# A change to a kernel

A Trainium2 kernel in raw Bass. Each change is traced through the code before it is run; then its result is given, and at the end why.

## The inputs

From the reference program:

~~~python
D_MODEL = 1024
BATCH = 1
SEQ = 512
DEPTH = 1
HEAD_DIM = 64
H_NSA = 4
H_DIL = 6
H_SB = 6
DIL_PAIRS = ((128, 1), (512, 4), (2048, 16))
N_DIL_GROUPS = len(DIL_PAIRS)
H_PER_DIL = H_DIL // N_DIL_GROUPS
CMP_LEN = 32
CMP_STRIDE = 16
CMP_HIDDEN = 128
SEL_BLOCK = 64
SEL_TOPK = 16
WIN_NSA = 512
Q_BLOCK = 128
D_FF = 4 * D_MODEL
N_SOFTMAX_HEADS = H_NSA + H_DIL
RMS_EPS = 1e-6
NEG_INF = -1e30
FORCE_BONUS = 1e4
NSA_Q_W = H_NSA * HEAD_DIM
NSA_KV_W = 6 * HEAD_DIM
NSA_GATE_W = 3 * H_NSA
DIL_W = 3 * H_DIL * HEAD_DIM
SB_W = 3 * H_SB * HEAD_DIM
D_PROJ = NSA_Q_W + NSA_KV_W + NSA_GATE_W + DIL_W + SB_W
PROJ_SPLITS = (NSA_Q_W, NSA_Q_W + NSA_KV_W, NSA_Q_W + NSA_KV_W + NSA_GATE_W,
               NSA_Q_W + NSA_KV_W + NSA_GATE_W + DIL_W)
D_CAT = (H_NSA + H_PER_DIL + H_SB) * HEAD_DIM
DEPTH_2 = 2
CHUNK = 64
N_MIXERS = 2
RWKV_HEAD = 64
RWKV_HEADS = D_MODEL // RWKV_HEAD
DECAY_LORA = 64
AAA_LORA = 64
MV_LORA = 32
GATE_LORA = 160
GN_EPS = 64e-5
CONV_WIDTH = 31
def setup_inputs(seed=0):
    out = dict(first_inputs(seed))
    for name, value in second_inputs(seed + 1).items():
        if name != "x":
            out[name + "_2"] = value
    return out
def setup_inputs(seed=0):
    import zlib
    import numpy as np
    out = dict(_drawn_inputs(seed))
    spreads = {}
    factors = {'norm_mix': 3.493,
     'qk_gain_nsa': 8.0,
     'qk_gain_dil': 8.0,
     'cmp_pe': 2.995,
     'mem_norm_g_2': 8.0,
     'norm_xattn_g_2': 8.0,
     'rwkv_w1_2': 3.434,
     'rwkv_w2_2': 3.43,
     'rwkv_ln_g_2': 3.316,
     'rwkv_ln_b_2': 8.0,
     'conv_b_in_2': 7.59,
     'conv_dw_b_2': 4.285,
     'conv_ln_g_2': 2.875,
     'conv_ln_b_2': 8.0,
     'conv_b_out_2': 5.16}
    for name, (base, spread) in spreads.items():
        noise = np.random.default_rng([zlib.crc32(name.encode()), seed]).standard_normal(out[name].shape)
        drawn = base * np.exp(spread * noise) if base else spread * noise
        out[name] = jnp.asarray(drawn.astype(out[name].dtype))
    for name, factor in factors.items():
        out[name] = (out[name] * factor).astype(out[name].dtype)
    return out
~~~

## The kernel

This version passes the check below. Parts that the changes do not touch are left out, as marked.

~~~python
from contextlib import ExitStack
import numpy as np
import concourse.bass as bass
from concourse import mybir
F32 = mybir.dt.float32
F32R = mybir.dt.float32r
ACT = mybir.ActivationFunctionType
ALU = mybir.AluOpType
AX = mybir.AxisListType
P = 128
T = 512
D = 1024
KD = D // P
HD = 64
NB = T // P
MEM = 256
RING = 4
AHEAD = 2
N_CMP = 31
# ... lines 20 to 22 left out
T_Q, T_CMP, T_KSEL, T_KWIN, T_V, T_DQ, T_DK, T_DV, T_SQ, T_SK, T_SV = 0, 2, 3, 4, 5, 6, 9, 12, 15, 18, 21
N_PROJ = 24
V_TILES = [T_V, T_DV, T_DV + 1, T_DV + 2, T_SV, T_SV + 1, T_SV + 2]
# ... lines 26 to 31 left out
VEC_SIZES = [("norm_mix", 8), ("norm_mlp", 8), ("mem_norm", 8), ("mix0", 8), ("mix1", 8),
             ("xattn0", 8), ("xattn1", 8), ("ffn0", 8), ("ffn1", 8), ("final", 8), ("mu", 48),
             ("w0", 8), ("a0", 8), ("k_k", 8), ("k_a", 8), ("r_k", 8), ("ln_g", 8), ("ln_b", 8),
             ("cb_in", 16), ("cdw", 8 * TAPS), ("cdw_b", 8), ("cln_g", 8), ("cln_b", 8), ("cb_out", 8),
             ("fdw0", 44 * 3), ("fdw1", 44 * 3), ("gains", 6)]
VEC = {}
_at = 0
for _n, _s in VEC_SIZES:
# ... lines 40 to 47 stand in the diff
    CST[_n] = _at
    _at += _s
N_CONST = _at
N_KEEP = CST["dist"]
class Signal:
    def __init__(self, nc, name):
        self.sem = nc.alloc_semaphore(name)
        self.base = 0
    def __call__(self, n):
        return self.base + n
class Core:
    def __init__(self, nc):
        self.nc = nc
        self.signals = {}
        self.tiles = 0
        self.chunk = 0
        self.first = self.limit = 0
    def tile(self, name, shape, dtype):
        self.tiles += 1
        return self.nc.sbuf_tensor(f"{name}_{self.tiles}", shape, dtype)
    def sig(self, *names):
        for n in names:
            if n not in self.signals:
                self.signals[n] = Signal(self.nc, n)
        out = [self.signals[n] for n in names]
        return out if len(out) > 1 else out[0]
    def slots(self):
        return [self.sig(f"slot{j}_loaded") for j in range(RING)]
    def vec(self, name, i):
        c = VEC[name] + i
        return self.vecs[:, c:c + 1]
# ... lines 79 to 86 left out
def load_everything(k, a):
    loaded, made, free, used, sq, ac = k.sig("loaded", "made", "bank_free", "chunk_used", "squared", "squares_added")
    with k.tile("sq0", [P, KD, T], F32) as sqt, k.nc.Block() as block:
        @block.sync
        def _(sp):
            sp.dma_start(k.x[:, :, :], a["x"]).then_inc(loaded.sem, 16)
        @block.scalar
        def _(act):
            act.dma_start(k.vecs[:, :], a["vecs"]).then_inc(loaded.sem, 16)
            act.dma_start(k.consts[:, :], a["consts"][:, 0:N_KEEP]).then_inc(loaded.sem, 16)
            act.wait_ge(loaded.sem, loaded(48))
            for m in range(KD):
                act.activation(sqt[:, m, :], k.x[:, m, :], ACT.Square).then_inc(sq.sem, 1)
# ... lines 100 to 119 left out
    k.bias = {1e-6: k.eps[:, 0:1], 64e-6: k.eps[:, 1:2], 64e-5: k.eps[:, 2:3], 1e-5: k.eps[:, 3:4], 1.0: k.eps[:, 4:5]}
# ... lines 121 to 124 left out
def open_ring(k, stack, n_chunks):
    k.raw = stack.enter_context(k.tile("raw", [P, RING, 1024], F32))
# ... lines 127 to 132 left out
        def _(sp):
            for n in range(RING + AHEAD):
                if n >= RING:
                    sp.wait_ge(lo_r.sem, lo_r(n - RING + 1))
                sp.dma_start(k.raw[:, n % RING, :], k.wall[k.first + n]).then_inc(slots[n % RING].sem, 16)
        @block.scalar
        def _(act):
            for n in range(AHEAD):
                act.wait_ge(slots[n].sem, slots[n](16))
                act.activation(k.w.hi[:, n, :], k.raw[:, n, :], ACT.Copy).then_inc(hi_r.sem, 1)
        @block.gpsimd
        def _(g):
            for n in range(AHEAD):
                g.wait_ge(hi_r.sem, hi_r(n + 1))
                g.tensor_tensor(k.w.lo[:, n, :], k.raw[:, n, :], as_float(k.w.hi[:, n, :]), ALU.subtract
                                ).then_inc(lo_r.sem, 1)
# ... lines 149 to 161 left out
def linear(k, m_tiles, kt, src, act=None, vector=None, pool=None, width=T, feed=None, unroll=False):
# ... lines 163 to 178 left out
    with nc.Block() as block:
        @block.sync
        def _(sp):
            ahead = AHEAD + RING
            def load(i, j):
                sp.wait_ge(lo_r.sem, lo_r(i * RING + (j + 1 + AHEAD)))
                s = (j + ahead) % RING
                at = k.chunk + j + ahead
# ... lines 187 to 265 left out
        def _(e):
            if feed is not None:
                feed.vector(e)
            if vector is not None:
                for i in (range(n_groups) if unroll else passes(e, n_groups, False, False)):
                    for j in range(4):
                        vector(e, i, j)
# ... lines 273 to 283 left out
def copy_out(k, out, scale=1.0, width=T):
# ... lines 285 to 289 left out
def residual(k, kt, src, per=1, bias=None, squares=True):
    used, free, added, sq, ac = k.sig("chunk_used", "bank_free", "added", "squared", "squares_added")
    with k.tile("sqr", [P, 2, T], F32) as sqt:
# ... lines 293 to 317 left out
        linear(k, KD, kt, src, vector=vector, act=act if squares_ else None, pool=pool if squares_ else None, unroll=True)
# ... lines 319 to 322 left out
class Norm:
# ... lines 324 to 327 left out
        pe.matmul(k.ps[:, 4, :], k.ones[:, :], k.squares[:, :], start=True, stop=True).then_inc(k.sig("summed").sem, 1)
    def scalar(self, act):
        k = self.k
        summed, root, whole_r, hi = k.sig("summed", "root", "normed", "fed_hi")
# ... lines 332 to 336 left out
    def vector(self, v):
        k = self.k
        root, inverse, whole_r, hi, fed = k.sig("root", "inverse", "normed", "fed_hi", "fed")
# ... lines 340 to 376 left out
class Mix:
# ... lines 378 to 381 left out
    def scalar(self, act):
        whole_r, hi = self.k.sig("normed", "fed_hi")
        for m in range(KD):
            act.wait_ge(whole_r.sem, whole_r(m + 1))
            act.activation(self.dst.hi[:, m, :], self.xm[:, m % 4, :], ACT.Copy).then_inc(hi.sem, 1)
    def vector(self, v):
# ... lines 388 to 393 left out
        for m in range(KD):
            if m >= 4:
                v.wait_ge(fed.sem, fed(m - 3))
            v.scalar_tensor_tensor(self.xm[:, m % 4, :], self.xx[:, m, :], k.vec("mu", 8 * self.i + m), self.h[:, m, :],
                                   ALU.mult, ALU.add).then_inc(whole_r.sem, 1)
# ... lines 399 to 406 left out
def gates_of(k, h, gates_w, gates, valid):
    wgl, gs, gt, gv = k.sig("gate_w_loaded", "gate_sums", "gates_made", "gates_masked")
    with k.nc.Block() as block:
        @block.tensor
        def _(pe):
            pe.wait_ge(wgl.sem, wgl(16))
            for b in range(NB):
                for m in range(KD):
                    mm = pe.matmul(k.ps[:, 4, b * 16:b * 16 + 12], h[:, m, b * P:(b + 1) * P], gates_w[:, m, :],
                                   start=(m == 0), stop=(m == KD - 1))
            mm.then_inc(gs.sem, 1)
        @block.scalar
        def _(act):
            act.wait_ge(gs.sem, gs(1))
            act.activation(gates[:, :, :], k.ps[:, 4, 0:64].rearrange("p (b g) -> p b g", b=NB)[:, :, 0:12],
                           ACT.Sigmoid).then_inc(gt.sem, 1)
        @block.vector
        def _(v):
            v.wait_ge(gt.sem, gt(1))
            v.tensor_scalar(gates[:, 0, 0:12:3], gates[:, 0, 0:12:3], valid, None, ALU.mult).then_inc(gv.sem, 1)
    wgl.base += 16
# ... lines 428 to 515 stand in the diff
            kv = pr[:, T_CMP, :].rearrange("p (n j) -> p j n", j=16)
            for half in range(2):
# ... lines 518 to 567 stand in the diff
    for h in range(4):
        for b, key in ((0, None), (1, T_KSEL), (2, T_KWIN)):
            units.append((T_Q + h // 2, h % 2, key, (0, 64 * (b == 2)), 0, SLOPES[6 + h]))
    for j in range(2):
        for g in range(3):
            units.append((T_DQ + g, j, T_DK + g, (1 + g, 64 * j), 1 + g, SLOPES[2 * g + j]))
    U = len(units)
    sc, bi, mx, ex, wt, scaled, scaled_v, tr, pt_r, pv, oe, sm, mg = k.sig(
        "scores", "biased", "maxima", "exps", "weights", "scaled_by_pool", "scaled_by_vector", "transposed", "transposed_out", "pv_done",
        "mixer_out", "small_steps", "merged_exps")
    with k.tile("sm_p", [P, U - 4, T - P], F32) as p_even, k.tile("sm_p2", [P, 2, T], F32) as p_odd, k.tile("sm_pc", [P, 2, 4, 32], F32) as p_cmp, \
          k.tile("sm_pt", [P, 3, T], F32) as pt, \
         k.tile("sm_st", [P, 2, 6, 32], F32) as st, nc.Block() as block:
        NM, L, W, E, NMM, EL = range(6)
# ... lines 582 to 593 left out
        def _(pe):
# ... lines 595 to 603 left out
            def turn(qb, u):
# ... lines 605 to 646 left out
        def _(v):
            def bias(qb, u):
# ... lines 649 to 758 left out
def stick_breaking(k, pr, vt, cat):
# ... lines 760 to 762 left out
    z_r, chain, ln_r, sp_raw, sp_r, l_r, at_raw, at_r, o_r, oe = k.sig(
        "z_ready", "softplus_steps", "softplus_log", "softplus_raw", "softplus_ready", "log_weights", "weights_raw",
        "weights_ready", "sb_out", "sb_out_taken")
    n = len(units)
    with k.tile("sb_sp", [P, 8, T], F32) as sp_t, k.tile("sb_at", [P, 8, T], F32) as at, \
# ... lines 768 to 863 left out
        def _(g):
            def strict(t):
                return g.affine_select(t, t, [[1, P]], ALU.is_ge, 0.0, base=-1, channel_multiplier=-1)
            for u in range(-4, n):
                if u + 4 < n:
                    g.wait_ge(sp_raw.sem, sp_raw(u + 5))
                    strict(sp_t[:, (u + 4) % 8, 0:P]).then_inc(sp_r.sem, 1)
# ... lines 871 to 873 left out
                strict(at[:, u % 8, 0:P]).then_inc(at_r.sem, 1)
# ... lines 875 to 879 left out
def first_block(k, a, stop):
    nc = k.nc
    with ExitStack() as outer:
        tile = lambda st, name, *shape: st.enter_context(k.tile(name, [P, *shape], F32))
        cat = tile(outer, "cat", 6, T)
        with ExitStack() as mixers:
            pr = tile(mixers, "proj", N_PROJ, T)
            far = tile(mixers, "dist", N_CONST - N_KEEP)
            gates = tile(mixers, "gates", NB, 12)
            kc = tile(mixers, "kc", 32)
            vc = tile(mixers, "vc", 64)
            dist = far[:, 0:2048].rearrange("p (a t) -> p a t", a=4)
            dist_cmp = far[:, 2048:2048 + 128].rearrange("p (a t) -> p a t", a=4)
            with ExitStack() as st:
                h = tile(st, "h", KD, T)
                gw = tile(st, "gates_w", KD, 12)
                with ExitStack() as st2:
                    hs = Split(st2, k, "h", KD, T)
                    far_loaded = k.sig("distances_loaded")
                    out = copy_out(k, pr)
                    def act(e, i, j):
                        if isinstance(i, int) and i == 0 and j == 0:
                            e.dma_start(far[:, :], a["consts"][:, N_KEEP:N_CONST]).then_inc(far_loaded.sem, 16)
                            e.dma_start(gw[:, :, :], a["w_gate"]).then_inc(k.sig("gate_w_loaded").sem, 16)
                        out(e, i, j)
                    linear(k, N_PROJ, KD, hs, act=act, feed=Norm(k, "norm_mix", hs, h))
                gates_of_valid = far[:, 2176:2177]
                with nc.Block() as block:
                    @block.vector
                    def _(v):
# ... lines 910 to 918 stand in the diff
        split_tiles(k, cat, cs, 6)
        residual(k, 6, cs)
    if stop == 1:
        return
    mlp(k)
def split_tiles(k, whole, dst, n):
    hi, lo = k.sig("fed_hi", "fed_lo")
    with k.nc.Block() as block:
        @block.scalar
        def _(act):
            for m in range(n):
                act.activation(dst.hi[:, m, :], whole[:, m, :], ACT.Copy).then_inc(hi.sem, 1)
        @block.vector
        def _(v):
            for m in range(n):
                v.wait_ge(hi.sem, hi(m + 1))
                v.tensor_tensor(dst.lo[:, m, :], whole[:, m, :], as_float(dst.hi[:, m, :]), ALU.subtract).then_inc(lo.sem, 1)
    hi.base += n
    lo.base += n
def mlp(k):
    used, free, relued, whole_r, hi, lo = k.sig("chunk_used", "bank_free", "relued", "hidden_whole", "hidden_hi", "hidden_lo")
    half = F1 // P // 2
    with ExitStack() as st:
        hs = Split(st, k, "h", KD, T)
        h = st.enter_context(k.tile("h", [P, KD, T], F32))
        hid = Split(st, k, "hidden", half, T)
        rl = st.enter_context(k.tile("relu", [P, 2, T], F32))
        sq = st.enter_context(k.tile("relu2", [P, 2, T], F32))
        def act(e, i, j):
# ... lines 948 to 951 left out
            e.activation(dyn(hid.hi, i * 4 + j), rl[:, j % 2, :], ACT.Square).then_inc(hi.sem, 1)
        def vector(e, i, j):
            e.wait_ge(relued.sem, relued(i * 4 + (j + 1)))
            e.tensor_tensor(sq[:, j % 2, :], rl[:, j % 2, :], k.ps[:, j, :], ALU.mult).then_inc(free.sem, 1)
# ... lines 956 to 964 left out
def time_mix_inputs(k, a, r, kk, vv, inner_w, inner_a, inner_g):
    nc = k.nc
    summed, root, inverse, normed, shifted, ld, mixed, sums, inner_r, xu = k.sig(
# ... lines 968 to 973 left out
            def _(pe):
                pe.matmul(k.ps[:, 4, :], k.ones[:, :], k.squares[:, :], start=True, stop=True).then_inc(summed.sem, 1)
            @block.scalar
            def _(act):
                act.wait_ge(summed.sem, summed(1))
                act.activation(k.root[:, :], k.ps[:, 4, :], ACT.Sqrt, scale=1.0 / D, bias=k.bias[1e-6]).then_inc(root.sem, 1)
# ... lines 980 to 1000 left out
            def _(sp):
                sp.dma_start(wa[:, :, :], a["lora_a"]).then_inc(ld.sem, 16)
# ... lines 1003 to 1036 left out
def low_rank_outputs(k, a, inner_w, inner_a, sg, aa):
    ld, s2, t2 = k.sig("lora_loaded", "lora_out", "lora_taken")
    with k.tile("lora_b", [P, 2, D], F32) as wb, k.nc.Block() as block:
        @block.sync
        def _(sp):
            sp.dma_start(wb[0:64, :, :], a["lora_b"][0:64, 0:2, :]).then_inc(ld.sem, 16)
# ... lines 1043 to 1053 left out
        def _(act):
            for n, (dst, bias) in enumerate(((sg, "w0"), (aa, "a0"))):
                for m in range(KD):
                    t = n * KD + m
                    act.wait_ge(s2.sem, s2(t + 1))
                    act.activation(dst[:, m, :], k.ps[:, 4 + t % 4, :], ACT.Sigmoid, bias=k.vec(bias, m)).then_inc(t2.sem, 1)
# ... lines 1060 to 1062 left out
class Pairs:
# ... lines 1064 to 1072 left out
        self.M, self.T, self.Tt, self.U, self.Mo = sb("M", 8, T), sb("T", 8, P), sb("Tt", 8, P), sb("U", 8, P), sb("Mo", 2, 8, P)
# ... lines 1074 to 1084 left out
        cut = lambda t: t.rearrange("p (c t) -> p c t", c=NB)
# ... lines 1086 to 1155 left out
        tv, tok, tokc, pr, prm, i1, t0, yc = k.sig("vec_vector", "by_token", "by_token_taken", "products", "masked",
                                                   "single_inverse", "single_turned", "y_taken")
# ... lines 1158 to 1189 left out
        pr, prm, i0, i1 = k.sig("products", "masked", "single_coupled", "single_inverse")
# ... lines 1191 to 1194 left out
        ident = k.ident.unsqueeze(1).to_broadcast([P, 4, P])
# ... lines 1196 to 1211 left out
            def _(v):
                for t in (self.S, self.Spc):
                    v.memset(t[:, :], 0.0).then_inc(self.k.sig("made").sem, 1)
                for step in range(5):
                    self.vectors_vector(v, 0, step)
                self.products_vector(v, 0)
            @block.scalar
            def _(act):
                for step in range(4):
                    self.vectors_scalar(act, 0, step)
                self.products_scalar(act, 0)
            @block.tensor
            def _(pe):
                for step in range(2):
                    self.vectors_tensor(pe, 0, step)
                self.products_tensor(pe, 0)
            @block.gpsimd
            def _(g):
                self.vectors_pool(g, 0)
# ... lines 1231 to 1233 left out
    def pair(self, p):
# ... lines 1235 to 1238 left out
        xr, xc, hr, hc, gs, gc = k.sig("ak_v", "ak_v_taken", "h_sums", "h_taken", "g_sums", "g_taken")
# ... lines 1240 to 1246 left out
        with k.nc.Block() as block:
# ... lines 1248 to 1335 left out
            def _(act):
# ... lines 1337 to 1358 left out
                for i in range(NB):
                    act.wait_ge(yr.sem, yr(i + 1))
                    act.activation(self.r[:, p, i * P:(i + 1) * P], k.ps[:, 6 + i % 2, 0:P], ACT.Copy).then_inc(yc.sem, 1)
# ... lines 1362 to 1364 left out
            def _(v):
                if more:
                    self.vectors_vector(v, p + 1, 0)
                for l in range(1, LV + 1):
                    for b in range(2):
                        if l < LV:
                            v.wait_ge(gr.sem, gr(2 * (l - 1) + b + 1))
                            v.tensor_tensor(units(Tm, b), units(Tm, b), self.bank(1 + 3 * b), ALU.add).then_inc(tu.sem, 1)
                        v.wait_ge(gtr.sem, gtr(2 * (l - 1) + b + 1))
                        v.tensor_tensor(units(Tt, b), units(Tt, b), self.bank(2 + 3 * b), ALU.add).then_inc(ttu.sem, 1)
# ... lines 1375 to 1377 left out
                v.wait_ge(hc.sem, hc(4))
                for i in range(NB):
# ... lines 1380 to 1383 left out
                    v.tensor_tensor(self.SA[:, i % 2, :], k.ps[:, 4, 0:P], self.H[:, i, :], ALU.add).then_inc(sat.sem, 1)
                    if i < NB - 1:
                        v.wait_ge(snr.sem, snr(i + 1))
                        v.wait_ge(ss.sem, ss(2 * i + 2))
                        for hh in range(2):
                            o = slice(64 * hh, 64 * hh + 64)
                            v.scalar_tensor_tensor(self.S[o, o], k.ps[o, 5, o], sm[o, 16 + i:17 + i], self.Spc[o, o],
                                                   ALU.mult, ALU.add).then_inc(st.sem, 1)
                if more:
                    self.products_vector(v, p + 1)
        for s, c in ((mo, 12), (ur, 12), (uc, 12), (gr, 10), (gtr, 12), (tu, 10), (ttu, 12), (xr, 2), (xc, 4), (hr, 2),
                     (hc, 4), (gs, 1), (gc, 4), (sar, 4), (sat, 4), (snr, 3), (st, 8), (ss, 8), (yr, 4), (yc, 4)):
            s.base += c
        if more:
# ... lines 1398 to 1449 stand in the diff
                act.wait_ge(ce.sem, ce(m + 1))
# ... lines 1451 to 1463 stand in the diff
    with ExitStack() as outer:
        tile = lambda st, name, *shape: st.enter_context(k.tile(name, [P, *shape], F32))
        r, kk, vv = (tile(outer, n, KD, T) for n in ("r", "kk", "vv"))
        inner_g, inner_w, inner_a = tile(outer, "inner_g", 2, T), tile(outer, "inner_w", T), tile(outer, "inner_a", T)
        with ExitStack() as first:
            open_ring(k, first, 3 * KD)
# ... lines 1470 to 1486 left out
def norm_memory(k, mem):
    squared, summed, root, inverse, normed = k.sig("squared", "summed", "root", "inverse", "normed")
    with k.tile("sqm", [P, KD, MEM], F32) as sq, k.nc.Block() as block:
        @block.scalar
        def _(act):
            for m in range(KD):
                act.activation(sq[:, m, :], mem[:, m, :], ACT.Square).then_inc(squared.sem, 1)
            act.wait_ge(summed.sem, summed(1))
            act.activation(k.root[:, 0:MEM], k.ps[:, 4, 0:MEM], ACT.Sqrt, scale=1.0 / D, bias=k.bias[1e-6]
                           ).then_inc(root.sem, 1)
        @block.tensor
        def _(pe):
            for m in range(KD):
                pe.wait_ge(squared.sem, squared(m + 1))
                mm = pe.matmul(k.ps[:, 4, 0:MEM], k.ones[:, :], sq[:, m, :], start=(m == 0), stop=(m == KD - 1))
            mm.then_inc(summed.sem, 1)
        @block.vector
        def _(v):
            v.wait_ge(root.sem, root(1))
            v.reciprocal(k.root[:, 0:MEM], k.root[:, 0:MEM]).then_inc(inverse.sem, 1)
            v.wait_ge(inverse.sem, inverse(1))
            for m in range(KD):
                v.scalar_tensor_tensor(mem[:, m, :], mem[:, m, :], k.vec("mem_norm", m), k.root[:, 0:MEM],
                                       ALU.mult, ALU.mult).then_inc(normed.sem, 1)
    for s, c in ((squared, KD), (summed, 1), (root, 1), (inverse, 1), (normed, KD)):
        s.base += c
def cross_attention(k, a, layer):
    nc = k.nc
    ml = k.sig("memory_loaded")
    with k.tile("km", [P, KD, MEM], F32) as km, k.tile("vt", [P, 2, D], F32) as vt:
        with k.tile("mem", [P, KD, MEM], F32) as mem, k.tile("kvm", [P, 2 * KD, MEM], F32) as kv:
            with nc.Block() as block:
                @block.sync
                def _(sp):
                    sp.dma_start(mem[:, :, :], a["mem"]).then_inc(ml.sem, 16)
                    sp.wait_ge(ml.sem, ml(16))
# ... lines 1523 to 1527 left out
            tr, te, kc = k.sig("transposed", "transposed_out", "keys_copied")
            with nc.Block() as block:
                @block.tensor
                def _(pe):
                    for n in range(4):
                        mb, half = n % 2, n // 2
                        for q in range(4):
                            mm = pe.transpose(k.ps[:, n, q * P:(q + 1) * P], kv[:, KD + 4 * half + q, mb * P:(mb + 1) * P], k.ident)
                        mm.then_inc(tr.sem, 1)
                @block.scalar
                def _(act):
                    for n in range(4):
                        act.wait_ge(tr.sem, tr(n + 1))
                        act.activation(vt[:, n % 2, (n // 2) * 512:(n // 2) * 512 + 512], k.ps[:, n, :], ACT.Copy
                                       ).then_inc(te.sem, 1)
                @block.gpsimd
                def _(g):
                    g.tensor_copy(km[:, :, :], kv[:, 0:KD, :]).then_inc(kc.sem, 1)
# ... lines 1546 to 1548 left out
        with k.tile("q", [P, KD, T], F32) as q_, k.tile("o", [P, KD, T], F32) as o_:
            with ExitStack() as st:
                h = st.enter_context(k.tile("h", [P, KD, T], F32))
                hs = Split(st, k, "h", KD, T)
                linear(k, KD, KD, hs, act=copy_out(k, q_, scale=1.0 / 16), feed=Norm(k, f"xattn{layer}", hs, h))
            sc, mx, ex, rc, wt, tr, te, po, oe = k.sig("scores", "maxima", "exps", "sums_inverted", "scaled", "transposed",
                                                       "transposed_out", "pv_done", "mixer_out")
            with k.tile("xp", [P, 4, MEM], F32) as p, k.tile("xpt", [P, 2, 2, T], F32) as pt, \
# ... lines 1557 to 1559 left out
                def _(pe):
# ... lines 1561 to 1568 left out
                    def turn(u):
                        pe.wait_ge(wt.sem, wt(u + 1))
                        if u >= 2:
                            pe.wait_ge(te.sem, te(u - 1))
                        for mb in range(2):
                            mm = pe.transpose(k.ps[:, 2 + u % 2, mb * P:(mb + 1) * P], p[:, u % 4, mb * P:(mb + 1) * P], k.ident)
                        mm.then_inc(tr.sem, 1)
# ... lines 1576 to 1708 left out
                def _(act):
                    for m in range(KD):
                        act.wait_ge(ac.sem, ac((m // 2) * 2 * V_TAPS + 2 * V_TAPS - (1 - m % 2)))
                        act.activation(y[:, m, :], k.ps[:, m % 4, :], ACT.Identity, bias=k.vec("cdw_b", m)).then_inc(ye.sem, 1)
# ... lines 1713 to 1717 left out
        me, ce, sq, va, rt, iv, n1, n2 = k.sig("gn_mean", "gn_centred", "gn_squared", "gn_var", "gn_root", "gn_inverse",
                                               "gn_scaled", "gn_shifted")
# ... lines 1720 to 1769 left out
        hs = Split(st, k, "h", KD, T)
# ... lines 1771 to 1773 left out
        tmp = st.enter_context(k.tile("ffn_t", [P, 2, T], F32))
        with nc.Block() as block:
            @block.gpsimd
            def _(g):
                g.memset(ub[:, :, 0:2], 0.0).then_inc(padz.sem, 1)
        padz.base += 1
        before = 0
# ... lines 1781 to 1822 left out
    summed, root, inverse, normed = k.sig("summed", "root", "inverse", "normed")
    with k.nc.Block() as block:
        @block.tensor
        def _(pe):
            pe.matmul(k.ps[:, 4, :], k.ones[:, :], k.squares[:, :], start=True, stop=True).then_inc(summed.sem, 1)
        @block.scalar
        def _(act):
            act.wait_ge(summed.sem, summed(1))
            act.activation(k.root[:, :], k.ps[:, 4, :], ACT.Sqrt, scale=1.0 / D, bias=k.bias[1e-6]).then_inc(root.sem, 1)
        @block.vector
        def _(v):
            v.wait_ge(root.sem, root(1))
            v.reciprocal(k.root[:, :], k.root[:, :]).then_inc(inverse.sem, 1)
            v.wait_ge(inverse.sem, inverse(1))
            for m in range(KD):
                v.scalar_tensor_tensor(k.x[:, m, :], k.x[:, m, :], k.vec("final", m), k.root[:, :],
                                       ALU.mult, ALU.mult).then_inc(normed.sem, 1)
# ... lines 1840 to 1870 left out
def build(nc, a, out, stop=None):
# ... lines 1872 to 1876 left out
    k.root = nc.alloc_sbuf_tensor("root", [P, T], F32)
    k.vecs = nc.alloc_sbuf_tensor("vecs", [P, N_VEC], F32)
    k.consts = nc.alloc_sbuf_tensor("consts", [P, N_KEEP], F32)
# ... lines 1880 to 1882 left out
    k.ps = nc.alloc_psum_tensor("ps", [P, 8, 512], F32)
    k.ident = k.cst("ident", 128)
    k.blockones = k.cst("blockones", 128)
# ... lines 1886 to 1902 left out
        def _(sp):
            sp.dma_start(out, k.x[:, :, :]).then_inc(stored.sem, 16)
            sp.wait_ge(stored.sem, stored(16))
# ... lines 1906 to 1914 left out
def layout(i):
# ... lines 1916 to 1922 left out
    cut = FFN_PARTS[0] * P
# ... lines 1924 to 1933 left out
    gains = np.concatenate([n["qk_gain_nsa"][0], n["qk_gain_dil"][0]])
# ... lines 1935 to 1950 left out
    w2 = n["cmp_w2"][0]
    return {
# ... lines 1953 to 1957 left out
        "cmp_w2": np.ascontiguousarray(np.concatenate([w2[0], w2[0], w2[1]], axis=1)),
        "cmp_pe": np.ascontiguousarray(n["cmp_pe"][0].transpose(0, 2, 1)).reshape(P, 32),
        "lora_a": np.ascontiguousarray(lora_a.reshape(KD, P, 288).transpose(1, 0, 2)),
        "lora_b": np.ascontiguousarray(lora_b.transpose(1, 0, 2)),
    }
def constants():
    p = np.arange(P)[:, None]
    q = np.arange(P)[None]
    c = {}
    c["ident"] = (p == q)
    c["blockones"] = (p // 64 == q // 64)
    c["negtri"] = -1.0 * (p >= q)
    c["m4"] = np.concatenate([p < q, p <= q, p < q, p <= q], axis=1)
    c["levels"] = np.concatenate([((p // b) % 2 == 0) & (q // b == p // b + 1) for b in (1, 2, 4, 8, 16, 32, 64)], axis=1)
    far = (p + 3 * P) - np.arange(T)[None]
    ok = [far >= 0, (far >= 0) & (far <= 128), (far >= 0) & (far % 4 == 0), (far >= 0) & (far % 16 == 0)]
    c["dist"] = np.concatenate([np.where(m, -1.0 * far, NEG) for m in ok], axis=1)
# ... lines 1975 to 1980 stand in the diff
    from concourse.bass_utils import run_bass_kernel_spmd as _run
    nc = _bacc.Bacc("TRN2", target_bir_lowering=False, num_devices=1)
    arrays, args = {}, {}
    for name, v in layout(inputs).items():
        arrays[f"in_{name}"] = v
        args[name] = nc.dram_tensor(f"in_{name}", v.shape, mybir.dt.from_np(v.dtype), kind="ExternalInput").ap()
# ... lines 1987 to 1990 left out
    return np.ascontiguousarray(y.transpose(2, 1, 0)).reshape(1, T, D)
~~~

## The check

Each version is built for the chip and then run in the instruction-level simulator with its race detector on. The run must end, and the outputs must be finite and agree with the reference within bounds. A version can fail by a data race, a semaphore race, a deadlock, NaN or inf, wrong values, a read of memory that it has not written, or a refusal by the build. The simulator fills memory that was never written with NaN and refuses most reads of bytes that still belong to an earlier tile. The race detector takes semaphore waits and drains, with what follows from them, as order. Queue order serves between TensorE's matmuls and transposes, except in the row-tile case below; on another engine it does not order a compute instruction's write after an earlier compute instruction's read, whatever the distance. It also counts as data races, when nothing orders them, two engines on one PSUM bank and 32-partition quadrant, reads included; two matmuls from different row tiles of one tiling mode into one bank and quadrant; and two Pool instructions in which different Q7 cores both read or both write the same 16 partitions, the cores being counted from each operand's start partition. A wait on an engine's compute instruction covers its earlier compute instructions. Most reads of SBUF or PSUM bytes last written under another tensor's name are refused, padding included.

## Change 1, to the kernel above

~~~diff
--- before.py
+++ after.py
@@ -40,8 +40,10 @@
     VEC[_n] = _at
     _at += _s
 N_VEC = _at
+HEAD_TILES = 10
 CONST_SIZES = [("ident", 128), ("blockones", 128), ("negtri", 128), ("m4", 512), ("levels", 7 * 128),
-               ("dist", 4 * 512), ("dist_cmp", 4 * 32), ("valid", 1)]
+               ("dist", 4 * 512), ("dist_cmp", 4 * 32), ("valid", 1),
+               ("pick", 4 * HEAD_TILES - 2), ("spread", HEAD_TILES * P), ("pick_scale", 1), ("pick_bias", 1)]
 CST = {}
 _at = 0
 for _n, _s in CONST_SIZES:
@@ -428,88 +430,97 @@
     gs.base += 1
     gt.base += 1
     gv.base += 1
-def values_by_token(k, pr, vt):
-    tr, te = k.sig("transposed", "transposed_out")
-    with k.nc.Block() as block:
+def prepare_mixers(k, a, pr, vt, far, kc, vc):
+    tiles = [(T_Q, 0), (T_Q + 1, 0)] + [(T_DQ + i, 4) for i in range(3)]
+    tiles += [(T_KSEL, 2), (T_KWIN, 3)] + [(T_DK + i, 5) for i in range(3)]
+    n, rows = len(tiles), 2 * len(tiles)
+    tr, te, sq_r, ss_r, rt_r, inv_r, sp_r, nr, qs = k.sig(
+        "transposed", "transposed_out", "squared", "heads_summed", "root", "inverse", "spread", "normed", "q_scaled")
+    ld, raw_r, hs, ge, ht, hc, out_r, c1, c2, c3, c4, c5 = k.sig(
+        "cmp_loaded", "cmp_raw", "cmp_hidden", "cmp_gelu", "cmp_turned", "cmp_turned_out", "cmp_out", "cmp_sq", "cmp_ss",
+        "cmp_rt", "cmp_inv", "cmp_done")
+    at = lambda name: CST[name] - N_KEEP
+    with k.tile("hn_sq", [P, 2, T], F32) as sq, k.tile("hn_rt", [P, 2, T], F32) as rt, \
+         k.tile("cw1", [P, 32, 128], F32) as w1, k.tile("cw2", [P, 192], F32) as w2, \
+         k.tile("cpe", [P, 32], F32) as pos, k.tile("craw", [P, 32, N_CMP], F32) as raw, \
+         k.tile("chid", [P, 2, 128], F32) as hid, k.tile("chidt", [P, 2, 32], F32) as hid_t, \
+         k.tile("ck", [P, 4, 32], F32) as tmp, k.nc.Block() as block:
+        @block.sync
+        def _(sp):
+            sp.dma_start(pos[:, :], a["cmp_pe"]).then_inc(ld.sem, 16)
+            sp.dma_start(w1[:, :, :], a["cmp_w1"]).then_inc(ld.sem, 16)
+            sp.dma_start(w2[:, :], a["cmp_w2"]).then_inc(ld.sem, 16)
         @block.tensor
         def _(pe):
-            for n, tile in enumerate(V_TILES):
-                if n >= 4:
-                    pe.wait_ge(te.sem, te(n - 3))
+            def turn(i):
+                if i >= 4:
+                    pe.wait_ge(te.sem, te(i - 3))
                 for b in range(NB):
-                    mm = pe.transpose(k.ps[:, 4 + n % 4, b * P:(b + 1) * P], pr[:, tile, b * P:(b + 1) * P], k.ident)
+                    mm = pe.transpose(k.ps[:, 4 + i % 4, b * P:(b + 1) * P], pr[:, V_TILES[i], b * P:(b + 1) * P],
+                                      k.ident)
                 mm.then_inc(tr.sem, 1)
+            for t in range(n):
+                if t < len(V_TILES):
+                    turn(t)
+                pe.wait_ge(sq_r.sem, sq_r(t + 1))
+                c = at("pick") + rows - 2 - 2 * t
+                pe.matmul(k.ps[0:rows, 0, :], far[:, c:c + rows], sq[:, t % 2, :], start=(t == 0), stop=(t == n - 1)
+                          ).then_inc(ss_r.sem, 1)
+            pe.wait_ge(raw_r.sem, raw_r(2))
+            for c in range(2):
+                o = 64 * c
+                for j in range(32):
+                    mm = pe.matmul(k.ps[0:N_CMP, 1 + c, 0:128], raw[o:o + 64, j, :], w1[o:o + 64, j, :],
+                                   start=(j == 0), stop=(j == 31))
+                mm.then_inc(hs.sem, 1)
+            pe.wait_ge(inv_r.sem, inv_r(1))
+            for t in range(n):
+                if t < 4:
+                    pe.wait_ge(te.sem, te(len(V_TILES)))
+                else:
+                    pe.wait_ge(nr.sem, nr(t - 3))
+                c = at("spread") + t * P
+                pe.matmul(k.ps[:, 4 + t % 4, :], far[0:rows, c:c + P], rt[0:rows, 1, :], start=True, stop=True
+                          ).then_inc(sp_r.sem, 1)
+                if t == 3:
+                    pe.wait_ge(ge.sem, ge(2))
+                    for c in range(2):
+                        mm = pe.transpose(k.ps[:, 3, 64 * c:64 * c + N_CMP], hid[0:N_CMP, c, :], k.ident[0:N_CMP, 0:N_CMP])
+                    mm.then_inc(ht.sem, 1)
+                if t == 5:
+                    pe.wait_ge(hc.sem, hc(1))
+                    pe.matmul(k.ps[:, 1, 0:N_CMP], w2[:, 0:128], hid_t[:, 0, 0:N_CMP], start=True, stop=True
+                              ).then_inc(out_r.sem, 1)
+                    pe.matmul(k.ps[0:N_CMP, 2, 0:64], hid_t[:, 1, 0:N_CMP], w2[:, 128:192], start=True, stop=True
+                              ).then_inc(out_r.sem, 1)
+                if t == 7:
+                    pe.wait_ge(c1.sem, c1(1))
+                    pe.matmul(k.ps[:, 3, 0:N_CMP], k.blockones, tmp[:, 1, 0:N_CMP], start=True, stop=True
+                              ).then_inc(c2.sem, 1)
         @block.scalar
         def _(act):
-            for n in range(len(V_TILES)):
-                act.wait_ge(tr.sem, tr(n + 1))
-                act.activation(vt[:, :, n, :], k.ps[:, 4 + n % 4, :].rearrange("p (b d) -> p b d", b=NB), ACT.Copy
-                               ).then_inc(te.sem, 1)
-    tr.base += len(V_TILES)
-    te.base += len(V_TILES)
-def head_norms(k, pr):
-    tiles = [(T_Q, 0, True), (T_Q + 1, 0, True), (T_KSEL, 2, False), (T_KWIN, 3, False)]
-    tiles += [(T_DQ + i, 4, True) for i in range(3)] + [(T_DK + i, 5, False) for i in range(3)]
-    sq_r, ss_r, rt_r, inv_r, nr, qs = k.sig("squared", "summed", "root", "inverse", "normed", "q_scaled")
-    n = len(tiles)
-    with k.tile("hn_sq", [P, 2, T], F32) as sq, k.tile("hn_rt", [P, 2, T], F32) as rt, \
-         k.nc.Block() as block:
-        @block.scalar
-        def _(act):
-            def square(t):
+            for t in range(n):
                 if t >= 2:
                     act.wait_ge(ss_r.sem, ss_r(t - 1))
                 act.activation(sq[:, t % 2, :], pr[:, tiles[t][0], :], ACT.Square).then_inc(sq_r.sem, 1)
-            square(0)
-            for t in range(n):
-                if t + 1 < n:
-                    square(t + 1)
-                act.wait_ge(ss_r.sem, ss_r(t + 1))
-                if t >= 2:
-                    act.wait_ge(inv_r.sem, inv_r(t - 1))
-                q = tiles[t][2]
-                act.activation(rt[:, t % 2, :], k.ps[:, t % 2, :], ACT.Sqrt, scale=1.0 if q else 1.0 / HD,
-                               bias=k.bias[64e-6 if q else 1e-6]).then_inc(rt_r.sem, 1)
-        @block.tensor
-        def _(pe):
-            for t in range(n):
-                pe.wait_ge(sq_r.sem, sq_r(t + 1))
-                if t >= 2:
-                    pe.wait_ge(rt_r.sem, rt_r(t - 1))
-                pe.matmul(k.ps[:, t % 2, :], k.blockones, sq[:, t % 2, :], start=True, stop=True).then_inc(ss_r.sem, 1)
-        @block.vector
-        def _(v):
-            for t in range(n):
-                v.wait_ge(rt_r.sem, rt_r(t + 1))
-                if t >= 2:
-                    v.wait_ge(nr.sem, nr(t - 1))
-                v.reciprocal(k.ps[:, 4 + t % 2, :], rt[:, t % 2, :]).then_inc(inv_r.sem, 1)
-                v.wait_ge(inv_r.sem, inv_r(t + 1))
-                v.scalar_tensor_tensor(pr[:, tiles[t][0], :], pr[:, tiles[t][0], :], k.vec("gains", tiles[t][1]),
-                                       k.ps[:, 4 + t % 2, :], ALU.mult, ALU.mult).then_inc(nr.sem, 1)
-        @block.gpsimd
-        def _(g):
-            for i in range(3):
-                g.tensor_scalar(pr[:, T_SQ + i, :], pr[:, T_SQ + i, :], 0.125, None, ALU.mult).then_inc(qs.sem, 1)
-    sq_r.base += n
-    ss_r.base += n
-    rt_r.base += n
-    inv_r.base += n
-    nr.base += n
-    qs.base += 3
-def compress(k, pr, w1_in, w2_in, pe_in, kc, vc):
-    ld, raw_r, hs, ge, out_r, c1, c2, c3, c4, c5 = k.sig(
-        "cmp_loaded", "cmp_raw", "cmp_hidden", "cmp_gelu", "cmp_out", "cmp_sq", "cmp_ss", "cmp_rt", "cmp_inv", "cmp_done")
-    nc = k.nc
-    with k.tile("cw1", [P, 32, 128], F32) as w1, k.tile("cw2", [P, 192], F32) as w2, \
-         k.tile("cpe", [P, 32], F32) as pos, k.tile("craw", [P, 32, N_CMP], F32) as raw, \
-         k.tile("chid", [P, 2, N_CMP], F32) as hid, k.tile("ck", [P, 4, 32], F32) as tmp, \
-         nc.Block() as block:
-        @block.sync
-        def _(sp):
-            sp.dma_start(pos[:, :], pe_in).then_inc(ld.sem, 16)
-            sp.dma_start(w1[:, :, :], w1_in).then_inc(ld.sem, 16)
-            sp.dma_start(w2[:, :], w2_in).then_inc(ld.sem, 16)
+                if t < len(V_TILES):
+                    act.wait_ge(tr.sem, tr(t + 1))
+                    act.activation(vt[:, :, t, :], k.ps[:, 4 + t % 4, :].rearrange("p (b d) -> p b d", b=NB), ACT.Copy
+                                   ).then_inc(te.sem, 1)
+            act.wait_ge(ss_r.sem, ss_r(n))
+            scale, bias = (far[0:rows, at(m):at(m) + 1] for m in ("pick_scale", "pick_bias"))
+            act.activation(rt[0:rows, 0, :], k.ps[0:rows, 0, :], ACT.Sqrt, scale=scale, bias=bias).then_inc(rt_r.sem, 1)
+            for c in range(2):
+                act.wait_ge(hs.sem, hs(c + 1))
+                act.activation(hid[0:N_CMP, c, :], k.ps[0:N_CMP, 1 + c, 0:128], ACT.Gelu_apprx_tanh).then_inc(ge.sem, 1)
+            act.wait_ge(ht.sem, ht(1))
+            act.activation(hid_t[:, :, 0:N_CMP], k.ps[:, 3, 0:128].rearrange("p (c n) -> p c n", c=2)[:, :, 0:N_CMP],
+                           ACT.Copy).then_inc(hc.sem, 1)
+            act.wait_ge(out_r.sem, out_r(1))
+            act.activation(tmp[:, 1, 0:N_CMP], k.ps[:, 1, 0:N_CMP], ACT.Square).then_inc(c1.sem, 1)
+            act.wait_ge(c2.sem, c2(1))
+            act.activation(tmp[:, 2, 0:N_CMP], k.ps[:, 3, 0:N_CMP], ACT.Sqrt, scale=1.0 / HD, bias=k.bias[1e-6]
+                           ).then_inc(c3.sem, 1)
         @block.vector
         def _(v):
             v.wait_ge(ld.sem, ld(48))
@@ -518,50 +529,30 @@
                 v.tensor_tensor(raw[:, 16 * half:16 * half + 16, :], kv[:, :, half:half + N_CMP],
                                 pos[:, 16 * half:16 * half + 16].unsqueeze(2).to_broadcast([P, 16, N_CMP]),
                                 ALU.add).then_inc(raw_r.sem, 1)
-            v.wait_ge(out_r.sem, out_r(2))
-            v.wait_ge(c1.sem, c1(1))
-            v.tensor_copy(tmp[:, 0, 0:N_CMP], k.ps[:, 2, 0:N_CMP]).then_inc(c5.sem, 1)
-            v.tensor_copy(vc[0:N_CMP, :], k.ps[0:N_CMP, 3, 0:64]).then_inc(c5.sem, 1)
+            v.wait_ge(rt_r.sem, rt_r(1))
+            v.reciprocal(rt[0:rows, 1, :], rt[0:rows, 0, :]).then_inc(inv_r.sem, 1)
+            for t in range(n):
+                v.wait_ge(sp_r.sem, sp_r(t + 1))
+                v.scalar_tensor_tensor(pr[:, tiles[t][0], :], pr[:, tiles[t][0], :], k.vec("gains", tiles[t][1]),
+                                       k.ps[:, 4 + t % 4, :], ALU.mult, ALU.mult).then_inc(nr.sem, 1)
+                if t == 7:
+                    v.wait_ge(c1.sem, c1(1))
+                    v.wait_ge(out_r.sem, out_r(2))
+                    v.tensor_copy(tmp[:, 0, 0:N_CMP], k.ps[:, 1, 0:N_CMP]).then_inc(c5.sem, 1)
+                    v.tensor_copy(vc[0:N_CMP, :], k.ps[0:N_CMP, 2, 0:64]).then_inc(c5.sem, 1)
             v.wait_ge(c3.sem, c3(1))
             v.reciprocal(tmp[:, 3, 0:N_CMP], tmp[:, 2, 0:N_CMP]).then_inc(c4.sem, 1)
             v.wait_ge(c4.sem, c4(1))
             v.scalar_tensor_tensor(kc[:, 0:N_CMP], tmp[:, 0, 0:N_CMP], k.vec("gains", 1), tmp[:, 3, 0:N_CMP],
                                    ALU.mult, ALU.mult).then_inc(c5.sem, 1)
-        @block.tensor
-        def _(pe):
-            pe.wait_ge(raw_r.sem, raw_r(2))
-            pe.wait_ge(ld.sem, ld(48))
-            for c in range(2):
-                o = 64 * c
-                for j in range(32):
-                    mm = pe.matmul(k.ps[:, c, 0:N_CMP], w1[o:o + 64, j, :], raw[o:o + 64, j, :],
-                                   start=(j == 0), stop=(j == 31))
-                mm.then_inc(hs.sem, 1)
-            pe.wait_ge(ge.sem, ge(2))
-            pe.matmul(k.ps[:, 2, 0:N_CMP], w2[:, 0:128], hid[:, 0, :], start=True, stop=True).then_inc(out_r.sem, 1)
-            pe.matmul(k.ps[0:N_CMP, 3, 0:64], hid[:, 1, :], w2[:, 128:192], start=True, stop=True).then_inc(out_r.sem, 1)
-            pe.wait_ge(c1.sem, c1(1))
-            pe.matmul(k.ps[:, 4, 0:N_CMP], k.blockones, tmp[:, 1, 0:N_CMP], start=True, stop=True).then_inc(c2.sem, 1)
-        @block.scalar
-        def _(act):
-            for c in range(2):
-                act.wait_ge(hs.sem, hs(c + 1))
-                act.activation(hid[:, c, :], k.ps[:, c, 0:N_CMP], ACT.Gelu_apprx_tanh).then_inc(ge.sem, 1)
-            act.wait_ge(out_r.sem, out_r(1))
-            act.activation(tmp[:, 1, 0:N_CMP], k.ps[:, 2, 0:N_CMP], ACT.Square).then_inc(c1.sem, 1)
-            act.wait_ge(c2.sem, c2(1))
-            act.activation(tmp[:, 2, 0:N_CMP], k.ps[:, 4, 0:N_CMP], ACT.Sqrt, scale=1.0 / HD, bias=k.bias[1e-6]
-                           ).then_inc(c3.sem, 1)
-    ld.base += 48
-    raw_r.base += 2
-    hs.base += 2
-    ge.base += 2
-    out_r.base += 2
-    c1.base += 1
-    c2.base += 1
-    c3.base += 1
-    c4.base += 1
-    c5.base += 3
+        @block.gpsimd
+        def _(g):
+            for i in range(3):
+                g.tensor_scalar(pr[:, T_SQ + i, :], pr[:, T_SQ + i, :], 0.125, None, ALU.mult).then_inc(qs.sem, 1)
+    for s, c in ((tr, len(V_TILES)), (te, len(V_TILES)), (sq_r, n), (ss_r, n), (rt_r, 1), (inv_r, 1), (sp_r, n), (nr, n),
+                 (qs, 3), (ld, 48), (raw_r, 2), (hs, 2), (ge, 2), (ht, 1), (hc, 1), (out_r, 2), (c1, 1), (c2, 1), (c3, 1),
+                 (c4, 1), (c5, 3)):
+        s.base += c
 def softmax_mixers(k, pr, vt, gates, dist, dist_cmp, kc, vc, cat):
     nc = k.nc
     units = []
@@ -910,9 +901,7 @@
                         v.wait_ge(far_loaded.sem, far_loaded(16))
                 gates_of(k, h, gw, gates, gates_of_valid)
             vt = tile(mixers, "values", NB, 7, P)
-            values_by_token(k, pr, vt)
-            head_norms(k, pr)
-            compress(k, pr, a["cmp_w1"], a["cmp_w2"], a["cmp_pe"], kc, vc)
+            prepare_mixers(k, a, pr, vt, far, kc, vc)
             stick_breaking(k, pr, vt, cat)
             softmax_mixers(k, pr, vt, gates, dist, dist_cmp, kc, vc, cat)
         cs = Split(outer, k, "cat", 6, T)
@@ -1398,52 +1387,49 @@
             self.advance_vectors()
             self.advance_products()
 def group_norm_and_gate(k, a, y, bonus, inner, z):
-    nc = k.nc
-    ld, go = k.sig("lora_loaded", "lora_out")
-    me, ce, sq, va, rt, iv, n1, n2, nd = k.sig("gn_mean", "gn_centred", "gn_squared", "gn_var", "gn_root", "gn_inverse",
-                                                "gn_scaled", "gn_shifted", "gn_done")
-    with k.tile("gwb", [P, 2, D], F32) as wb, k.tile("gsq", [P, 2, T], F32) as sqt, \
-         k.tile("grt", [P, 2, T], F32) as rtt, nc.Block() as block:
+    rows, pick_cols = 2 * KD, N_CONST - CST["pick"]
+    ld, me, ce, sq, va, rt, iv, sp_r, go, n1, n2, nd = k.sig(
+        "lora_loaded", "gn_mean", "gn_centred", "gn_squared", "gn_summed", "gn_root", "gn_inverse", "gn_spread", "lora_out",
+        "gn_scaled", "gn_shifted", "gn_done")
+    with k.tile("gwb", [P, 2, D], F32) as wb, k.tile("gpick", [P, pick_cols], F32) as picks, \
+         k.tile("gsq", [P, 2, T], F32) as sqt, k.tile("grt", [P, 2, T], F32) as rtt, k.nc.Block() as block:
         @block.sync
         def _(sp):
+            sp.dma_start(picks[:, :], a["consts"][:, CST["pick"]:N_CONST]).then_inc(ld.sem, 16)
             sp.dma_start(wb[:, :, :], a["lora_b"][:, 2:4, :]).then_inc(ld.sem, 16)
-        @block.vector
-        def _(v):
-            for m in range(KD):
-                v.wait_ge(me.sem, me(m + 1))
-                v.scalar_tensor_tensor(y[:, m, :], k.ps[:, m % 2, :], -1.0 / 64, y[:, m, :], ALU.mult, ALU.add
-                                       ).then_inc(ce.sem, 1)
-                v.wait_ge(rt.sem, rt(m + 1))
-                v.reciprocal(k.ps[:, 4, :], rtt[:, m % 2, :]).then_inc(iv.sem, 1)
-                v.wait_ge(iv.sem, iv(m + 1))
-                v.scalar_tensor_tensor(y[:, m, :], y[:, m, :], k.vec("ln_g", m), k.ps[:, 4, :], ALU.mult, ALU.mult
-                                       ).then_inc(n1.sem, 1)
-                v.wait_ge(n1.sem, n1(m + 1))
-                v.scalar_tensor_tensor(y[:, m, :], y[:, m, :], k.vec("ln_b", m), bonus[:, m, :], ALU.add, ALU.add
-                                       ).then_inc(n2.sem, 1)
-                v.wait_ge(n2.sem, n2(m + 1))
-                v.wait_ge(go.sem, go(m + 1))
-                v.tensor_tensor(z[:, m, :], y[:, m, :], k.ps[:, 5 + m % 2, :], ALU.mult).then_inc(nd.sem, 1)
         @block.tensor
         def _(pe):
-            pe.wait_ge(ld.sem, ld(16))
             def mean(m):
                 if m >= 2:
                     pe.wait_ge(ce.sem, ce(m - 1))
                 pe.matmul(k.ps[:, m % 2, :], k.blockones, y[:, m, :], start=True, stop=True).then_inc(me.sem, 1)
+            def gate(m):
+                if m >= 3:
+                    pe.wait_ge(nd.sem, nd(m - 2))
+                pe.matmul(k.ps[:, 5 + m % 3, :], wb[:, 0, m * P:(m + 1) * P], inner[:, 0, :], start=True, stop=False)
+                pe.matmul(k.ps[:, 5 + m % 3, :], wb[0:32, 1, m * P:(m + 1) * P], inner[0:32, 1, :], start=False, stop=True
+                          ).then_inc(go.sem, 1)
             mean(0)
+            mean(1)
+            pe.wait_ge(ld.sem, ld(32))
             for m in range(KD):
-                if m + 1 < KD:
-                    mean(m + 1)
+                pe.wait_ge(sq.sem, sq(m + 1))
+                c = HEAD_TILES * 2 - 2 - 2 * m
+                pe.matmul(k.ps[0:rows, 2, :], picks[:, c:c + rows], sqt[:, m % 2, :], start=(m == 0), stop=(m == KD - 1)
+                          ).then_inc(va.sem, 1)
+                if m + 2 < KD:
+                    mean(m + 2)
+            for m in range(3):
+                gate(m)
+            pe.wait_ge(iv.sem, iv(1))
+            for m in range(KD):
                 if m >= 2:
-                    pe.wait_ge(nd.sem, nd(m - 1))
-                pe.matmul(k.ps[:, 5 + m % 2, :], wb[:, 0, m * P:(m + 1) * P], inner[:, 0, :], start=True, stop=False)
-                pe.matmul(k.ps[:, 5 + m % 2, :], wb[0:32, 1, m * P:(m + 1) * P], inner[0:32, 1, :], start=False, stop=True
-                          ).then_inc(go.sem, 1)
-                pe.wait_ge(sq.sem, sq(m + 1))
-                if m >= 2:
-                    pe.wait_ge(rt.sem, rt(m - 1))
-                pe.matmul(k.ps[:, 2 + m % 2, :], k.blockones, sqt[:, m % 2, :], start=True, stop=True).then_inc(va.sem, 1)
+                    pe.wait_ge(n1.sem, n1(m - 1))
+                c = CST["spread"] - CST["pick"] + m * P
+                pe.matmul(k.ps[:, 3 + m % 2, :], picks[0:rows, c:c + P], rtt[0:rows, 1, :], start=True, stop=True
+                          ).then_inc(sp_r.sem, 1)
+                if m >= 1 and m + 2 < KD:
+                    gate(m + 2)
         @block.scalar
         def _(act):
             for m in range(KD):
@@ -1451,13 +1437,38 @@
                 if m >= 2:
                     act.wait_ge(va.sem, va(m - 1))
                 act.activation(sqt[:, m % 2, :], y[:, m, :], ACT.Square).then_inc(sq.sem, 1)
-                act.wait_ge(va.sem, va(m + 1))
+            act.wait_ge(va.sem, va(KD))
+            act.activation(rtt[0:rows, 0, :], k.ps[0:rows, 2, :], ACT.Sqrt, scale=1.0 / 64, bias=k.bias[64e-5][0:rows]
+                           ).then_inc(rt.sem, 1)
+        @block.vector
+        def _(v):
+            for m in range(KD):
+                v.wait_ge(me.sem, me(m + 1))
+                v.scalar_tensor_tensor(y[:, m, :], k.ps[:, m % 2, :], -1.0 / 64, y[:, m, :], ALU.mult, ALU.add
+                                       ).then_inc(ce.sem, 1)
+            v.wait_ge(rt.sem, rt(1))
+            v.reciprocal(rtt[0:rows, 1, :], rtt[0:rows, 0, :]).then_inc(iv.sem, 1)
+            def shift(m):
+                v.wait_ge(n1.sem, n1(m + 1))
+                v.scalar_tensor_tensor(y[:, m, :], y[:, m, :], k.vec("ln_b", m), bonus[:, m, :], ALU.add, ALU.add
+                                       ).then_inc(n2.sem, 1)
+            def gated(m):
+                v.wait_ge(n2.sem, n2(m + 1))
+                v.wait_ge(go.sem, go(m + 1))
+                v.tensor_tensor(z[:, m, :], y[:, m, :], k.ps[:, 5 + m % 3, :], ALU.mult).then_inc(nd.sem, 1)
+            for m in range(KD + 2):
+                if m < KD:
+                    v.wait_ge(sp_r.sem, sp_r(m + 1))
+                    v.scalar_tensor_tensor(y[:, m, :], y[:, m, :], k.vec("ln_g", m), k.ps[:, 3 + m % 2, :],
+                                           ALU.mult, ALU.mult).then_inc(n1.sem, 1)
+                if 1 <= m <= KD:
+                    shift(m - 1)
                 if m >= 2:
-                    act.wait_ge(iv.sem, iv(m - 1))
-                act.activation(rtt[:, m % 2, :], k.ps[:, 2 + m % 2, :], ACT.Sqrt, scale=1.0 / 64, bias=k.bias[64e-5]
-                               ).then_inc(rt.sem, 1)
-    ld.base += 16
-    for s in (me, ce, sq, va, rt, iv, n1, n2, nd, go):
+                    gated(m - 2)
+    ld.base += 32
+    for s in (rt, iv):
+        s.base += 1
+    for s in (me, ce, sq, va, sp_r, go, n1, n2, nd):
         s.base += KD
 def rwkv(k, a, ring):
     nc = k.nc
@@ -1975,6 +1986,11 @@
     far = (np.arange(NB)[None, :, None] * P + np.arange(P)[:, None, None]) - (16 * np.arange(32)[None, None] + 31)
     c["dist_cmp"] = np.where(far >= 0, -1.0 * far, NEG).reshape(P, -1)
     c["valid"] = (p >= 31)
+    u = np.arange(4 * HEAD_TILES - 2)[None] - (2 * HEAD_TILES - 2)
+    c["pick"] = (p // 64 == u)
+    c["spread"] = np.concatenate([(p == 2 * m + q // 64) for m in range(HEAD_TILES)], axis=1)
+    c["pick_scale"] = np.where(p < HEAD_TILES, 1.0, 1.0 / HD)
+    c["pick_bias"] = np.where(p < HEAD_TILES, HD * 1e-6, 1e-6)
     return np.ascontiguousarray(np.concatenate([c[m].astype(np.float32) for m, _ in CONST_SIZES], axis=1))
 def kernel(**inputs):
     import concourse.bacc as _bacc
~~~

### Trace

1. The hunks in order.
 - Constants: `HEAD_TILES = 10`; `pick` (38 columns), `spread` (1280), `pick_scale` and `pick_bias` are appended after `valid`. `far` and the input array `a["consts"]` grow by 1320 columns.
 - `values_by_token`, `head_norms` and `compress` become one block, `prepare_mixers`: bank 0 (head sums), 1 and 2 (compress), 3 (turned hidden, squares), 4 to 7 (V transposes, then spreads); semaphores `heads_summed`, `spread`, `cmp_turned` and `cmp_turned_out` are new.
 - The call site changes to the merged function.
 - `group_norm_and_gate`: banks 0/1 means, 2 picks, 3/4 spreads, 5 to 7 gates; new tile `gpick`; PE, ACT and DVE are rescheduled.
 - `constants()` gains the four arrays.

2. Constants. `pick[p, idx]` is 1 where p//64 == idx-18. For tile t the slice starts at 18-2t, so column r selects r-2t == p//64 and row 2t+p//64 receives the head sum. The last index used is 18+19 = 37, inside 38. `spread` sends row 2t+q//64 to partition q. Rows 0 to 9 are the five query tiles, which come first in `tiles`, so `p < HEAD_TILES` picks scale 1 and bias 64e-6 for exactly them. `valid` stays at far column 2176. The values agree with the removed formulas.

3. Space at the first linear. Visible bytes per partition: x 16384, root 2048, vecs (taking TAPS as 31) 3000, consts 7168, raw 16384, cat 12288, proj 49152, far 13988, gates/kc/vc 576, h 16384, gates_w 384, a hi/lo split 32768. That is 170524. The ring's split and some constants are in lines left out; a four-slot split would add 32768 and the small tiles some 3 KiB, near 206.4 thousand against about 212,800. The total cannot be formed exactly, and nothing printed exceeds the limit.

4. `prepare_mixers`, first loop. At t=0 PE turns V tile 0 into bank 4, waits `sq_r(1)` and starts bank 0. At t=4 `turn(4)` waits `te(1)`, which ACT posts at its t=0. ACT at t=4 waits `ss_r(3)`, posted by PE at t=2, before it overwrites `sq[:, 0]`, last read by matmul 2. At t=9 there is no turn and bank 0 gets its `stop`. ACT reads bank 0 only after `ss_r(10)`. Neither side waits on something behind its own wait.

5. Compress part. Could PE read `w1` before its DMA lands, now that `pe.wait_ge(ld.sem, ld(48))` is gone? `raw_r(2)` comes from vector instructions after `v.wait_ge(ld.sem, ld(48))`, so the order carries over, for `w2` also. Row tile 0 writes bank 1 and row tile 64 writes bank 2, never the same one. The hidden result is now [31,128]; the transposes of `hid[0:N_CMP, c, :]` restore [128,31] in bank 3 at columns 0 and 64, all written before ACT reads them after `ht(1)`.

6. Spread loop. t=0..3 wait `te(7)`, so banks 4 to 7 are drained. t=4 waits `nr(1)` for bank 4; t=9 waits `nr(6)` for bank 5. At t=5 `hc(1)` needs `ht(1)`, posted at t=3. At t=7 PE posts `sp_r(8)`, then waits `c1(1)`, which needs only `out_r(1)` from t=5. Vector at t=7 waits `sp_r(8)`, `c1(1)` and `out_r(2)`, all obtainable. ACT's bank 1 read ends before vector's, by `c1(1)`. Vector's in-place writes of `pr` follow ACT's squares through `rt_r(1)`. The `scale` pointer operand is legal: the Trainium skill's ScalarE page gives scale and bias as immediates or [128,1] pointer operands. `tmp[:, 0]` is read after `c4(1)`, whose producer is later than the copy on the same engine. This block closes.

7. `group_norm_and_gate`, first half. Mean m+2 waits `ce(m+1)` before reusing bank m%2; `sqt[:, m%2]` is guarded by `va(m-1)`; the square root waits `va(8)`. At m=5 PE issues mean(7) after `ce(6)`, which vector posts for index 5 without needing the spread. The reciprocal waits `rt(1)`. Both DMAs total 32 on `ld`, as waited. This half runs through.

8. Second half, PE. Gates 0, 1 and 2 fill banks 5, 6 and 7 without a wait on `nd`. After `iv(1)`:
 - m=0: spread(0) posts `sp_r(1)`; `m >= 1` is false, so no gate.
 - m=1: spread(1) posts `sp_r(2)`; 3 < 8, so `gate(3)` runs and does `pe.wait_ge(nd.sem, nd(m - 2))` with its m=3, which is `nd(1)`.
 - m=2: only after that would spread(2) post `sp_r(3)`.

9. Does vector deliver `nd(1)` on two spreads alone? `nd` is incremented only in `gated`.
 - m=0: waits `sp_r(1)`, posts n1=1.
 - m=1: waits `sp_r(2)`, posts n1=2, then `shift(0)` posts n2=1.
 - m=2: first `v.wait_ge(sp_r.sem, sp_r(m + 1))`, that is `sp_r(3)`; then `shift(1)`; only then `gated(0)`, which would post the first `nd`.
 So PE stops at `nd(1)` before spread(2), and vector stops at `sp_r(3)` before `gated(0)`. Each wait stands ahead of the other's increment in its own in-order stream.

10. Could a stale base satisfy either wait? `nd` and `sp_r` count from their own bases, each advanced by KD after the block, and the printed increments give exactly KD of each. In the block itself `nd` is still at its base, so `nd(1)` is unmet. PE's queue may pull LDWEIGHTS ahead, per the Trainium skill's TensorE page, but MATMULs stay in program order, so spread(2) cannot pass the wait.

11. The remainder, briefly. Spread(2) would wait `n1(1)`, already met. Gates 4 to 7 repeat the same one-step lag: `gate(4)` at m=2 needs `nd(2)`, from vector's m=3 after `sp_r(4)`. Bank use 3/4 against 5 to 7 is disjoint.

12. Weighing. The first merged block appears ordered and numerically equal to the old ones, and space shows no certain overflow. The gating loop contains a cycle that does not depend on timing: `gate(3)` needs `gated(0)`, which sits behind spread(2), which sits behind `gate(3)`. The forecast is that the version hangs in `group_norm_and_gate`, with TensorE and VectorE waiting on each other.

Verdict before the run: it deadlocks (chance of passing: 3 in 100).

### Result

The version deadlocked.

~~~text
DeadlockException: Deadlock detected!
simulate(): machine quiescent with 42 timeline(s) still parked — deadlock:
  core 0 I-11288: parked on SemWait { wait: SyncWait { sync_type: semaphore, id: 216, ant_name: Some("gn_done"), wait_mode: sem_ge_imm, wait_value: Some(1), wait_reg: None }, receive_overhead_ns: 29 }
  core 0 I-11367: parked on SemWait { wait: SyncWait { sync_type: semaphore, id: 213, ant_name: Some("gn_spread"), wait_mode: sem_ge_imm, wait_value: Some(3), wait_reg: None }, receive_overhead_ns: 7 }
[cut]
~~~

## Trying a fix

Steps 8 to 10 found this: I-11288 waits for `gn_done` at 1, which is `gate(3)` on TensorE, and I-11367 for `gn_spread` at 3 on VectorE. The message is cut. Each gate after the third must be issued one spread later; step 11's lag covers `gate(4)` to `gate(7)`.

~~~diff
--- before.py
+++ after.py
@@ -1429,6 +1429,6 @@
                 pe.matmul(k.ps[:, 3 + m % 2, :], picks[0:rows, c:c + P], rtt[0:rows, 1, :], start=True, stop=True
                           ).then_inc(sp_r.sem, 1)
-                if m >= 1 and m + 2 < KD:
-                    gate(m + 2)
+                if m >= 2 and m + 1 < KD:
+                    gate(m + 1)
         @block.scalar
         def _(act):
~~~

`gate(m + 1)` now waits `nd(m - 1)`, posted by `gated(m - 2)` in vector iteration m, which needs only spreads already issued. Gates 3 to 7 still run once each, so `go` still counts eight, and each bank wait still covers its reader. The patch adds no space. The risk is a race or a wrong value in later work that the deadlock hid; the printed lines show none. Chance of passing: 90 in 100.

The patched version passed the check.

The run confirms that holding back gates 3 to 7 removes the deadlock; the patched version was not run on a chip. It cures the fault, and gives up one spread of the gates' lead. The cause says "must be issued one spread later", but that is one choice: calling `gated(m - 2)` before VectorE's wait on `sp_r(m + 1)` also breaks the cycle in the code, untried. The rest of the change stays, its hunks not tested one by one.

## Why change 1 failed

The deciding rule comes from the code: an in-order stream cannot pass a wait whose increment depends on its own later instructions. Before the change, the gate of tile m waited only for tile m-2 to be finished, and all of that tile's matmuls stood earlier in the stream. A chip would likely hang too (not run): the Trainium skill's page on debugging hangs names unsatisfiable semaphore waits as a cause of hangs.

The trace in hindsight. The forecast was right, and by the real cause: steps 8 and 9 decided it. The message settles step 10's question, since neither wait was met by an earlier count. Step 3's space estimate rested partly on lines left out; the version was built and simulated, which closes it. The patched version leaves the merged `prepare_mixers` block as it was and passed, so in the simulator the conclusions of steps 4 to 6, that the block is ordered and closes, hold as well.

To carry over. When work is software-pipelined across two engines, write out the trip at which each one first posts the count the other waits for, including the lag of a stage such as `gated(m - 2)`. Check that no engine waits for a count that depends on its own later instruction.
